# A change to a kernel

A Trainium2 kernel in Tile. Each change is traced through the code before it is run; then its result is given, and at the end why.

## The reference

~~~python
import math
import jax, jax.numpy as jnp
from jax import lax
import numpy as np
D_MODEL = 1024
BATCH = 1
SEQ = 1024
DEPTH = 2
N_A_LAYERS = DEPTH // 2
N_B_LAYERS = DEPTH - N_A_LAYERS
A_HEADS = 8
A_HEAD_DIM = D_MODEL // A_HEADS // 2
B_HEADS = 16
B_HEAD_DIM = D_MODEL // B_HEADS
D_FF = 2816
CONV_WIDTH = 3
N_BUCKETS = 32
MAX_DISTANCE = 128
Q_BLOCK = 128
RMS_EPS = 1e-6
SUBLN_EPS = 1e-5
NEG_INF = -1e30
kernel_name = "yoco_diffattn_fox_convffn"
def rms_norm(x, gain, eps=RMS_EPS):
    xf = x.astype(jnp.float32)
    y = xf * lax.rsqrt(jnp.mean(xf * xf, axis=-1, keepdims=True) + eps)
    return (y * gain.astype(jnp.float32)).astype(x.dtype)
def t5_bucket(dist):
    max_exact = N_BUCKETS // 2
    d = jnp.maximum(dist, 0)
    log_ratio = jnp.log(jnp.maximum(d, 1).astype(jnp.float32) / max_exact) / math.log(MAX_DISTANCE / max_exact)
    large = jnp.minimum(max_exact + (log_ratio * (N_BUCKETS - max_exact)).astype(jnp.int32), N_BUCKETS - 1)
    return jnp.where(d < max_exact, d, large)
def lambda_init_fn(layer_idx):
    return 0.8 - 0.6 * math.exp(-0.3 * layer_idx)
def diff_attention(x, w_qkv, w_o, lam_q1, lam_k1, lam_q2, lam_k2, subln_g, rel_bias, lambda_init):
    B, S, _ = x.shape
    qkv = x @ w_qkv
    nq = 2 * A_HEADS * A_HEAD_DIM
    q, k, v = jnp.split(qkv, [nq, 2 * nq], axis=-1)
    q = q.reshape(B, S, A_HEADS, 2, A_HEAD_DIM).astype(jnp.float32) * (A_HEAD_DIM ** -0.5)
    k = k.reshape(B, S, A_HEADS, 2, A_HEAD_DIM).astype(jnp.float32)
    v = v.reshape(B, S, A_HEADS, 2 * A_HEAD_DIM).astype(jnp.float32)
    lam = (jnp.exp(jnp.sum(lam_q1.astype(jnp.float32) * lam_k1.astype(jnp.float32)))
           - jnp.exp(jnp.sum(lam_q2.astype(jnp.float32) * lam_k2.astype(jnp.float32)))
           + lambda_init)
    outs = []
    for i in range(S // Q_BLOCK):
        q0 = i * Q_BLOCK
        k_end = q0 + Q_BLOCK
        dist = jnp.arange(q0, k_end)[:, None] - jnp.arange(k_end)[None, :]
        bias = jnp.moveaxis(rel_bias[t5_bucket(dist)].astype(jnp.float32), -1, 0)
        logits = jnp.einsum('bqhcd,bkhcd->bchqk', q[:, q0:k_end], k[:, :k_end]) + bias[None, None]
        logits = jnp.where(dist >= 0, logits, NEG_INF)
        p = jax.nn.softmax(logits, axis=-1)
        attn = p[:, 0] - lam * p[:, 1]
        outs.append(jnp.einsum('bhqk,bkhe->bqhe', attn, v[:, :k_end]))
    o = jnp.concatenate(outs, axis=1)
    o = rms_norm(o, subln_g, SUBLN_EPS) * (1.0 - lambda_init)
    return o.reshape(B, S, A_HEADS * 2 * A_HEAD_DIM).astype(x.dtype) @ w_o
def shared_kv(h, kv_norm, w_kvf, b_f):
    B, S, _ = h.shape
    kvf = rms_norm(h, kv_norm) @ w_kvf
    k, v, f_logit = jnp.split(kvf, [B_HEADS * B_HEAD_DIM, 2 * B_HEADS * B_HEAD_DIM], axis=-1)
    k = k.reshape(B, S, B_HEADS, B_HEAD_DIM).astype(jnp.float32)
    v = v.reshape(B, S, B_HEADS, B_HEAD_DIM).astype(jnp.float32)
    log_f = jax.nn.log_sigmoid(f_logit.astype(jnp.float32) + b_f.astype(jnp.float32))
    c = jnp.cumsum(log_f, axis=1)
    return k, v, jnp.transpose(c, (0, 2, 1))
def forgetting_attention(x, w_q, w_o, k, v, c):
    B, S, _ = x.shape
    q = (x @ w_q).reshape(B, S, B_HEADS, B_HEAD_DIM).astype(jnp.float32) * (B_HEAD_DIM ** -0.5)
    outs = []
    for i in range(S // Q_BLOCK):
        q0 = i * Q_BLOCK
        k_end = q0 + Q_BLOCK
        dist = jnp.arange(q0, k_end)[:, None] - jnp.arange(k_end)[None, :]
        decay = c[:, :, q0:k_end, None] - c[:, :, None, :k_end]
        logits = jnp.einsum('bqhd,bkhd->bhqk', q[:, q0:k_end], k[:, :k_end]) + decay
        logits = jnp.where(dist >= 0, logits, NEG_INF)
        p = jax.nn.softmax(logits, axis=-1)
        outs.append(jnp.einsum('bhqk,bkhd->bqhd', p, v[:, :k_end]))
    o = jnp.concatenate(outs, axis=1)
    return o.reshape(B, S, B_HEADS * B_HEAD_DIM).astype(x.dtype) @ w_o
def conv_ffn(x, w_in, conv_w, conv_b, w_out):
    u = x @ w_in
    u = lax.conv_general_dilated(u, conv_w[:, None, :].astype(u.dtype), window_strides=(1,),
                                 padding=[(CONV_WIDTH - 1, 0)],
                                 dimension_numbers=('NWC', 'WIO', 'NWC'),
                                 feature_group_count=2 * D_FF) + conv_b
    gate, val = jnp.split(u, 2, axis=-1)
    return (jax.nn.gelu(gate) * val) @ w_out
def setup_inputs(seed: int = 0) -> dict:
    key = jax.random.key(seed)
    ks = iter(jax.random.split(key, 32))
    nrm = lambda shape, s: jax.random.normal(next(ks), shape, jnp.float32) * s
    gain = lambda shape: 1.0 + nrm(shape, 0.05)
    D, F = D_MODEL, D_FF
    return {
        "x": nrm((BATCH, SEQ, D), 1.0),
        "rel_bias": nrm((N_BUCKETS, A_HEADS), 0.2),
        "a_norm_pre": gain((N_A_LAYERS, D)),
        "a_norm_post": gain((N_A_LAYERS, D)),
        "a_w_qkv": nrm((N_A_LAYERS, D, 3 * 2 * A_HEADS * A_HEAD_DIM), D ** -0.5),
        "a_lam_q1": nrm((N_A_LAYERS, A_HEAD_DIM), 0.1),
        "a_lam_k1": nrm((N_A_LAYERS, A_HEAD_DIM), 0.1),
        "a_lam_q2": nrm((N_A_LAYERS, A_HEAD_DIM), 0.1),
        "a_lam_k2": nrm((N_A_LAYERS, A_HEAD_DIM), 0.1),
        "a_subln": gain((N_A_LAYERS, 2 * A_HEAD_DIM)),
        "a_w_o": nrm((N_A_LAYERS, 2 * A_HEADS * A_HEAD_DIM, D), D ** -0.5),
        "kv_norm": gain((D,)),
        "w_kvf": jnp.concatenate([nrm((D, 2 * B_HEADS * B_HEAD_DIM), D ** -0.5),
                                  nrm((D, B_HEADS), 0.1 * D ** -0.5)], axis=-1),
        "b_f": 3.0 + nrm((B_HEADS,), 0.1),
        "b_norm_pre": gain((N_B_LAYERS, D)),
        "b_norm_post": gain((N_B_LAYERS, D)),
        "b_w_q": nrm((N_B_LAYERS, D, B_HEADS * B_HEAD_DIM), D ** -0.5),
        "b_w_o": nrm((N_B_LAYERS, B_HEADS * B_HEAD_DIM, D), D ** -0.5),
        "ffn_norm_pre": gain((DEPTH, D)),
        "ffn_norm_post": gain((DEPTH, D)),
        "ffn_w_in": nrm((DEPTH, D, 2 * F), D ** -0.5),
        "ffn_conv_w": nrm((DEPTH, CONV_WIDTH, 2 * F), CONV_WIDTH ** -0.5),
        "ffn_conv_b": nrm((DEPTH, 2 * F), 0.02),
        "ffn_w_out": nrm((DEPTH, F, D), F ** -0.5),
    }
def reference(x, rel_bias, a_norm_pre, a_norm_post, a_w_qkv, a_lam_q1, a_lam_k1, a_lam_q2, a_lam_k2,
              a_subln, a_w_o, kv_norm, w_kvf, b_f, b_norm_pre, b_norm_post, b_w_q, b_w_o,
              ffn_norm_pre, ffn_norm_post, ffn_w_in, ffn_conv_w, ffn_conv_b, ffn_w_out):
    h = x
    for l in range(DEPTH):
        if l < N_A_LAYERS:
            a = diff_attention(rms_norm(h, a_norm_pre[l]), a_w_qkv[l], a_w_o[l],
                               a_lam_q1[l], a_lam_k1[l], a_lam_q2[l], a_lam_k2[l],
                               a_subln[l], rel_bias, lambda_init_fn(l))
            h = h + rms_norm(a, a_norm_post[l])
        else:
            if l == N_A_LAYERS:
                k_sh, v_sh, c_sh = shared_kv(h, kv_norm, w_kvf, b_f)
            j = l - N_A_LAYERS
            a = forgetting_attention(rms_norm(h, b_norm_pre[j]), b_w_q[j], b_w_o[j], k_sh, v_sh, c_sh)
            h = h + rms_norm(a, b_norm_post[j])
        f = conv_ffn(rms_norm(h, ffn_norm_pre[l]), ffn_w_in[l], ffn_conv_w[l], ffn_conv_b[l], ffn_w_out[l])
        h = h + rms_norm(f, ffn_norm_post[l])
    return h
_drawn_inputs = setup_inputs
def setup_inputs(seed=0):
    import zlib
    import numpy as np
    out = dict(_drawn_inputs(seed))
    spreads = {}
    factors = {'a_lam_q1': 8.0, 'b_norm_pre': 3.897}
    for name, (base, spread) in spreads.items():
        noise = np.random.default_rng([zlib.crc32(name.encode()), seed]).standard_normal(out[name].shape)
        drawn = base * np.exp(spread * noise) if base else spread * noise
        out[name] = __import__('jax').numpy.asarray(drawn.astype(out[name].dtype))
    for name, factor in factors.items():
        out[name] = (out[name] * factor).astype(out[name].dtype)
    return out
~~~

## The kernel

This version passes the check below. Parts that the changes do not touch are left out, as marked.

~~~python
import math
from contextlib import ExitStack
import concourse.bass as bass
import concourse.tile as tile
from concourse import mybir
from concourse._compat import with_exitstack
F32 = mybir.dt.float32
F32R = mybir.dt.float32r
BF16 = mybir.dt.bfloat16
AF = mybir.ActivationFunctionType
ALU = mybir.AluOpType
P = 128
D = 1024
S = 1024
NB = S // P
HALF = 512
HA = 8
HB = 16
FF = 2816
NJ = FF // P
EPS = 1e-6
SUB_EPS = 1e-5
LAM0 = 0.8 - 0.6 * math.exp(0.0)
NBUF = {"x": 16, "wr": 2, "w": 8, "t": 28}
class Weights:
    def __init__(self, k, reqs):
        self.k, self.reqs = k, reqs
        self.used = self.loaded = self.split = self.gains = 0
        self.raw, self.done = {}, {}
    def load(self, n):
        while self.loaded < min(n, len(self.reqs)):
            ap, gain, shape = self.reqs[self.loaded]
            size = shape[0] * shape[1]
            t = self.k.tile("wr", tag="wr")
            self.k.nc.sync.dma_start(out=t[:, :size], in_=ap)
            self.raw[self.loaded] = t
            self.loaded += 1
            self.gained(self.loaded - 1)
    def gained(self, n):
        while self.gains < n:
            _, gain, shape = self.reqs[self.gains]
            if gain is not None:
                v = self.raw[self.gains][:, :shape[0] * shape[1]].rearrange("p (a b) -> p a b", a=shape[0])
                self.k.nc.gpsimd.tensor_tensor(
                    out=v, in0=v, in1=gain.unsqueeze(2).to_broadcast([P, shape[0], shape[1]]), op=ALU.mult
                )
            self.gains += 1
    def coming(self):
        if self.used < len(self.reqs):
            self.make(self.used + (2 if self.reqs[self.used][2][0] == 4 else 1))
    def make(self, n):
        self.load(n)
        self.gained(min(n, len(self.reqs)))
        while self.split < min(n, len(self.reqs)):
# ... lines 55 to 58 left out
            hi, lo = (self.k.tile(n, F32R, tag="x" if len(shape) == 3 else "w") for n in ("wh", "wl"))
# ... lines 60 to 66 left out
    def next(self, ahead=0, far=2):
        i = self.used
        self.used += 1
        self.make(i + 1)
        self.load(i + 1 + far)
        self.make(i + 1 + ahead)
        return self.done.pop(i)
class Kernel:
    def __init__(self, tc, ctx, a, out):
        self.tc, self.nc, self.a, self.out = tc, tc.nc, a, out
        self.const = ctx.enter_context(tc.tile_pool(name="const", bufs=1))
        self.stat = ctx.enter_context(tc.tile_pool(name="stat", bufs=2))
        self.pools = {k: ctx.enter_context(tc.tile_pool(name=k, bufs=n)) for k, n in NBUF.items()}
        self.dram = ctx.enter_context(tc.tile_pool(name="dram", bufs=1, space=bass.MemoryType.DRAM))
        psum = ctx.enter_context(tc.tile_pool(name="ps", bufs=1, space=bass.MemoryType.PSUM))
        self.ps = psum.tile([P, 8 * HALF], F32, name="ps")
        self.n = 0
        self.mlast = [6, 7]
        self.held = None
    def tile(self, name, dt=F32, shape=None, tag="t"):
        self.n += 1
        shape = shape or [P, 4 * (256 + HB) if tag in ("w", "wr") else D]
        return self.pools[tag].tile(shape, dt, tag=tag, name=f"{name}{self.n}")
    def small(self, shape, name, dt=F32):
        return self.const.tile(shape, dt, name=name)
    def bank(self, b, n=HALF):
        return self.ps[:, b * HALF:b * HALF + n]
    def mbank(self, hold=False):
        b = next(b for b in self.mlast if b != self.held)
        self.used_bank(b)
        if hold:
            self.held = b
        return b
    def used_bank(self, b):
        self.mlast.remove(b)
        self.mlast.append(b)
    def setup(self):
        nc, a = self.nc, self.a
        self.gain = self.small([P, 5, 8], "gain")
        self.ident = self.small([P, P], "ident")
        self.mask = self.small([P, P], "mask")
        self.mhalf = self.small([P, 8], "mhalf")
        self.subg = self.small([P, 1], "subg")
        self.cconst = self.small([P, HA], "cconst")
        self.neglam = self.small([P, 1], "neglam")
        nc.vector.memset(self.mhalf, -0.5)
    def setup_more(self):
# ... lines 114 to 117 left out
        lt = self.tile("lam")
        for i, n in enumerate(("lam_q1", "lam_k1", "lam_q2", "lam_k2")):
            nc.sync.dma_start(out=lt[:, i * 64:(i + 1) * 64], in_=a[n].to_broadcast([P, 64]))
        ls = self.stat.tile([P, 4], F32, tag="lam", name="lams")
# ... lines 122 to 132 left out
    def bias_table(self):
# ... lines 134 to 137 left out
        hotr = self.tile("hotr", F32R)
        nc.vector.tensor_copy(out=hotr[0:33, :384], in_=hot[0:33, :384])
        wide = [self.tile("rbw", F32R, [P, HA, P]) for _ in range(2)]
# ... lines 141 to 143 left out
        self.stages = [self.tile("stage") for _ in range(4)]
# ... lines 145 to 153 left out
    def bias_store(self):
        self.rep = self.dram.tile([P, HA * 384], F32, name="rep")
        for q, stage in enumerate(self.stages):
            self.nc.sync.dma_start(out=self.rep[:, q * 768:(q + 1) * 768], in_=stage[:, :768])
        self.stages = None
    def strip(self, h):
        nc = self.nc
        t = self.tile("strip")
        nc.vector.tensor_copy(out=t[:, :768], in_=self.cconst[:, h:h + 1].to_broadcast([P, 768]))
        nc.sync.dma_start(
            out=t[:, 768:], in_=bass.AP(self.rep.tensor, self.rep.offset + 127 + h * 384, [[HA * 384 - 1, P], [1, 256]])
        )
        return t
    def rstd(self, out, ss, n, eps):
        nc = self.nc
        nc.gpsimd.tensor_scalar(out=out, in0=ss, scalar1=1.0 / n, scalar2=eps, op0=ALU.mult, op1=ALU.add)
        nc.gpsimd.tensor_tensor(out=out, in0=out, in1=self.mhalf[:, :out.shape[1]], op=ALU.pow)
    def square(self, src, ss, junk):
        return self.nc.scalar.activation(out=junk, in_=src, func=AF.Square, accum_out=ss)
    def transposes(self, xs, half, kcs, banks, gain):
        nc = self.nc
        for i, kc in enumerate(kcs):
# ... lines 176 to 180 left out
            if half == 0:
                if kc == 0:
                    self.xh, self.xl = [], []
                self.xh.append(self.tile("xh", F32R, tag=self.x_tag))
                self.xl.append(self.tile("xl", F32R, tag=self.x_tag))
# ... lines 186 to 190 left out
            else:
                g = self.gain[:, gain, kc:kc + 1]
                self.turned = nc.scalar.activation(out=hi, in_=self.bank(b), func=AF.Copy, scale=g)
                nc.vector.scalar_tensor_tensor(
                    out=lo, in0=self.bank(b), scalar=g, in1=hi, op0=ALU.mult, op1=ALU.subtract
                )
    def load_post(self, gpost):
        g = self.tile("gpost")
        self.nc.sync.dma_start(out=g, in_=gpost.to_broadcast([P, D]))
        return g
    def sweep_source(self, n):
        nc = self.nc
        half, j = divmod(2 * self.sourced, n)
        self.sourced += 1
        if half > 1:
            return
        for jj in (j, j + 1):
            src = self.source(half, jj)
            s = self.tile("src", F32R, [P, 2, HALF])
            nc.scalar.copy(out=s[:, 0], in_=src)
            nc.vector.tensor_tensor(out=s[:, 1], in0=src, in1=s[:, 0], op=ALU.subtract)
            self.parts.append(s)
# ... lines 213 to 233 left out
    def pump(self):
        if self.later:
            self.later.pop(0)()
    def flush(self):
        while self.later:
            self.later.pop(0)()
    def make_post(self, gpost_ap, h_in, h_out, final):
        nc = self.nc
        g = self.load_post(gpost_ap)
        st = self.stat.tile([P, 8, 4], F32, tag="post", name="post")
# ... lines 244 to 246 left out
        def old(tb):
            if tb < NB and tb not in hold:
                t = self.tile("hold")
                nc.sync.dma_start(out=t, in_=h_in[tb * P:(tb + 1) * P, :])
                hold[tb] = t
        def end(ps):
            tb = NB - 1
            self.flush()
            f, h = self.tile("f"), hold.pop(tb)
            half = [slice(0, HALF), slice(HALF, D)]
            ss, r = st[:, tb, 2:4], st[:, tb, 1:2]
            junk = self.tile("junk")
# ... lines 259 to 269 left out
        def post(tb, ps):
            if final and tb == NB - 1:
                return end(ps)
            f = self.tile("f")
# ... lines 274 to 290 left out
                    def third():
                        nc.vector.tensor_scalar(out=f, in0=h, scalar1=st[:, tb, 3:4], scalar2=None, op0=ALU.mult)
                        self.xs[tb] = f
# ... lines 294 to 296 left out
    def early(self, gain, t, banks=(0, 2, 4)):
        b0, b1, b2 = banks
        if t == 1:
            self.transposes([self.xs[i] for i in range(4)], 0, (0, 1), (b0, b0 + 1), gain)
        if t == 2:
            self.transposes([self.xs[i] for i in range(4)], 0, (2, 3), (b1, b1 + 1), gain)
        if t == 3:
            self.flush()
            self.transposes([self.xs[i] for i in range(4)], 0, (4, 5, 6, 7), (b2, b2 + 1, b0, b0 + 1), gain)
            self.second_half = lambda banks: self.transposes(
                [self.xs[i] for i in range(4, 8)], 1, range(8), banks, gain
            )
    def sweeps_begin(self, source, n, gpost, h_in, h_out, final):
        self.source, self.sourced, self.parts = source, 0, []
        self.sweep_post = self.make_post(gpost, h_in, h_out, final)
        self.sweep_source(n)
    def sweeps(self, n, gain, final):
        self.sweep(n, 0, self.sweep_post)
        self.x_tag = "x"
        self.sweep(n, 1, self.sweep_post, None if final else lambda t: self.early(gain, t))
        self.flush()
    def output_plan(self, gpost, h_in, h_out, gain, n, per):
# ... lines 319 to 321 left out
        def begin():
            self.mlast = [4, 5]
            o["post"] = self.make_post(gpost, h_in, h_out, False)
        def weight():
            o["w"].append(self.w.next(far=1))
        at = lambda step, *f: self.todo.setdefault(step, []).extend(f)
        first = n - per
        at(first, begin)
        for k in range(8):
            at(first + k * per // 8, weight)
        for tb in range(4):
            at(first + per // 4, lambda tb=tb: self.out_load(tb, 0, 6))
        eng = nc.gpsimd if per == NB else nc.vector
        at(first + 3 * per // 8, lambda: self.out_split(0, 0, 6, eng))
        for j in range(6):
            at(first + (3 + j) * per // 8, lambda j=j: self.out_mm(0, j, j + 1))
        at(n - 2, *[lambda tb=tb: self.out_load(tb, 6, 7) for tb in range(4)])
        for tb in range(1, 4):
            at(n - 2 + tb, lambda tb=tb: self.out_split(tb, 0, 6, nc.gpsimd))
        at(n + 4, *[lambda tb=tb: self.out_split(tb, 6, 7, nc.vector) for tb in range(4)])
        at(n + 4, *[lambda tb=tb: self.out_mm(tb, 0, 6) for tb in range(1, 4)])
        at(n + 4, *[lambda tb=tb: self.out_mm(tb, 6, 7) for tb in range(4)])
    def out_load(self, tb, c0, c1):
        r = self.out_state["raw"]
        if tb not in r:
            r[tb] = self.tile("oraw", shape=[P, 7, P])
        self.nc.sync.dma_start(
            out=r[tb][:, c0:c1], in_=self.o_dram[c0:c1, :, tb * P:(tb + 1) * P].rearrange("h p t -> p h t")
        )
    def out_split(self, tb, c0, c1, eng):
        nc, s = self.nc, self.out_state
        if tb not in s["part"]:
            s["part"][tb] = tuple(self.tile("o" + n, F32R, [P, 8, P], tag="w") for n in "hl")
        oh, ol = s["part"][tb]
        src = self.o_last[:, tb * P:(tb + 1) * P].unsqueeze(1) if c0 == 7 else s["raw"][tb][:, c0:c1]
        nc.scalar.copy(out=oh[:, c0:c1], in_=src)
        eng.tensor_tensor(out=ol[:, c0:c1], in0=src, in1=oh[:, c0:c1], op=ALU.subtract)
    def out_mm(self, tb, j0, j1):
        nc, s = self.nc, self.out_state
        oh, ol = s["part"][tb]
        b = 2 * ((tb + 3) % 4)
        for j in range(j0, j1):
            wh, wl = s["w"][j]
            for i, (o, wt) in enumerate(((oh, wh), (oh, wl), (ol, wh))):
                for c in range(2):
                    nc.tensor.matmul(
                        self.bank(b + c), o[:, j], wt[:, 0, c * HALF:(c + 1) * HALF],
                        start=j == 0 and i == 0, stop=j == 7 and i == 2,
                    )
# ... lines 371 to 391 left out
    def ffn(self, l, gpost, h_in, h_out, gain, final):
        nc = self.nc
        conv = self.const.tile([P, 2 * NJ, 4], F32, tag="conv", name=f"conv{l}")
        nc.sync.dma_start(out=conv, in_=self.a["conv"][l])
        g_dram = self.dram.tile([2, NJ, P, HALF], F32, name=f"g{l}")
# ... lines 397 to 399 left out
        def weights(j):
            if j == NJ:
                self.w.make(self.w.used + 2)
            if j < NJ and j not in w_t:
                w_t[j] = [self.w.next(far=1), self.w.next(far=2)]
        def sums(j):
            t = [self.tile("ws", F32R, [P, 2, 4, P]) for _ in range(4)]
            op = nc.gpsimd.tensor_tensor
            for i in range(2):
                g, v = w_t[j][0][i], w_t[j][1][i]
                a11, a12, a21, a22 = g[:, 0:4], g[:, 4:8], v[:, 0:4], v[:, 4:8]
                s1, s2, s3, s4 = (x[:, i] for x in t)
                op(out=s1, in0=a21, in1=a22, op=ALU.add)
                op(out=s2, in0=s1, in1=a11, op=ALU.subtract)
                op(out=s3, in0=a11, in1=a21, op=ALU.subtract)
                op(out=s4, in0=a12, in1=s2, op=ALU.subtract)
            s_t[j] = t
        def token_sums(eng, i, kcs):
            x = (self.xh, self.xl)[i]
            for kc in kcs:
                b11, b12 = (x[kc][:, c] for c in toks)
                b21, b22 = (x[kc + 4][:, c] for c in toks)
                t12, t34 = (self.tile("xs", F32R, [P, 2, HALF], tag="x") for _ in range(2))
# ... lines 423 to 429 left out
        def products(j, v, half):
            wh, wl = w_t[j][v]
            b = 4 * (j % 2) + 2 * v + half
            for kc in range(8):
                for i, (w, x) in enumerate(((wh, self.xh), (wh, self.xl), (wl, self.xh))):
                    nc.tensor.matmul(
                        self.bank(b), w[:, kc], x[kc][:, toks[half]], start=kc == 0 and i == 0, stop=kc == 7 and i == 2
                    )
        def winograd(j):
# ... lines 439 to 442 left out
            e = self.tile("e", shape=[P, 2, HALF])
            f = self.tile("f", shape=[P, 2, HALF])
            x = lambda half, k0: ([self.xh[k0 + k][:, toks[half]] for k in range(4)],
                                  [self.xl[k0 + k][:, toks[half]] for k in range(4)])
            sw = lambda n: (s[n - 1][:, 0], s[n - 1][:, 1])
            tw = lambda n: [[t_c[i, k][n - 1] for k in range(4)] for i in range(2)]
            def low(o, w, b, start=False):
                n = 0
                for k in range(4):
                    for i in range(2):
                        nc.tensor.matmul(o, w[i][:, k], b[1 - i][k], start=start and n == 0, stop=n == 7, skip_group_check=not start)
                        n += 1
            def main(o, w, half, start=False):
                for k in range(8):
                    nc.tensor.matmul(
                        o, w[:, k], self.xh[k][:, toks[half]], start=start and k == 0, stop=k == 7,
                        skip_group_check=not start,
                    )
            g = (gh, gl)
            add = lambda out, a, b: nc.vector.tensor_tensor(out=out, in0=a, in1=b, op=ALU.add)
            low(c11, [t[:, 0:4] for t in g], x(0, 0), True)
            nc.scalar.copy(out=e[:, 0], in_=c11)
# ... lines 465 to 483 left out
        def act(j, v):
            ps = self.ps[:, (4 * (j % 2) + 2 * v) * HALF:(4 * (j % 2) + 2 * v) * HALF + S]
            cw = conv[:, 2 * j + v]
            y = self.tile("y")
            nc.scalar.activation(out=y, in_=ps, func=AF.Identity, scale=cw[:, 2:3], bias=cw[:, 3:4])
            for k in (1, 2):
                nc.vector.scalar_tensor_tensor(
# ... lines 491 to 502 left out
        def source(half, j):
            for jj in (j - j % 2, j - j % 2 + 2, j - j % 2 + 4):
                k = (half, jj) if jj < NJ else (half + 1, jj - NJ)
                if k[0] < 2 and k not in loaded:
                    loaded[k] = self.tile("g", shape=[P, 2, HALF])
                    nc.sync.dma_start(
                        out=loaded[k], in_=g_dram[k[0], k[1]:k[1] + 2].rearrange("j p c -> p j c")
                    )
            t = loaded[half, j - j % 2]
            return t[:, j % 2]
# ... lines 513 to 538 left out
    def qk_pieces(self, unit):
# ... lines 540 to 542 left out
        def piece(which, half, part):
# ... lines 544 to 561 left out
            if half == 0 and which == "q":
                made["QS"] = [self.tile("qs", F32R) for _ in range(2)]
            elif half == 0:
                made["KH"] = [self.tile("kh", F32R) for _ in range(2)]
                made["KL"] = self.tile("kl", F32R)
# ... lines 567 to 591 left out
            if half == 1:
                made.pop("w" + which)
        return {(which, half): [lambda which=which, half=half, part=part: piece(which, half, part) for part in (0, 1)]
                for which in "qk" for half in (0, 1)}
    def v_pieces(self, pair, layer_b):
# ... lines 597 to 601 left out
        def piece(tb):
            if tb == 0:
                made["w"] = [self.w.next(), self.w.next()]
                made["V"] = [self.tile("v", F32R) for _ in range(4)]
                if gates:
                    made["f"] = self.tile("f", shape=[P, NB, HB])
# ... lines 608 to 639 left out
            if tb == 7:
                made.pop("w")
                if gates:
                    self.forget_gates(made.pop("f"))
        return [lambda tb=tb: piece(tb) for tb in range(NB)]
    def sbank(self, i):
        n = 1 if i < 4 else 2
        b = self.sring + self.sring % n
        self.sring = (b + n) % 4
        return b % 4
    def scores(self, made, c, i, b):
        nc = self.nc
        w = P * (i + 1)
        up = slice(c * 64, c * 64 + 64)
        first = min(512, max(256, w)) if w != 640 else 384
        start = b * HALF + (HALF - first if w > HALF else 0)
        for n0, n1 in ((0, first), (first, w)) if w > HALF else ((0, first),):
            o = self.ps[:, start + n0:start + n1]
            q = slice(i * P, (i + 1) * P)
            nc.tensor.matmul(o, made["QS"][c][:, q], made["KH"][c][:, n0:n1], start=True, stop=False)
            nc.tensor.matmul(o, made["QS"][c][up, q], made["KL"][up, n0:n1], start=False, stop=True)
        return self.ps[:, start:start + w]
    def softmax(self, s, t, other, w, mn, l):
        nc = self.nc
        nc.vector.tensor_tensor_reduce(
            out=t[:, :w], in0=s, in1=other, scale=1.0, scalar=3e38, op0=ALU.add, op1=ALU.min, accum_out=mn
        )
        nc.scalar.activation(out=t[:, :w], in_=t[:, :w], func=AF.Exp, scale=-1.0, bias=mn, accum_out=l)
    def turn(self, p, i, pt):
        nc = self.nc
        col = (i % 2) * P
        for j0 in range(0, i + 1, 4):
            n = min(4, i + 1 - j0)
            self.trot = (self.trot + 1) % 2
            b = 4 + self.trot
            for j in range(n):
                nc.tensor.transpose(
                    self.ps[:, b * HALF + j * P:b * HALF + (j + 1) * P], p[:, (j0 + j) * P:(j0 + j + 1) * P], self.ident
                )
            sg = j0 // 4
            if (0, sg) not in pt:
                pt[0, sg] = self.tile("pth", F32R, [P, 4, 256])
                pt[1, sg] = self.tile("ptl", F32R, [P, 4, 256])
            src = self.bank(b, n * P).rearrange("p (j q) -> p j q", j=n)
            hi, lo = (pt[x, sg][:, 0:n, col:col + P] for x in (0, 1))
            with self.tc.high_priority(50):
                nc.scalar.copy(out=hi, in_=src)
                nc.vector.tensor_tensor(out=lo, in0=src, in1=hi, op=ALU.subtract)
        if i % 2 == 0:
            j = i + 1
            for x in (0, 1):
                nc.gpsimd.tensor_scalar(
                    out=pt[x, j // 4][:, j % 4, 0:P], in0=self.ident, scalar1=0.0, scalar2=1.0,
                    op0=ALU.mult, op1=ALU.mult,
                )
    def row(self, cols, where):
        self.nc.sync.dma_start(out=where.rearrange("a (t p) -> p (a t)", p=P), in_=cols)
    def start_pieces(self, layer_b):
        v = self.v_pieces(0, layer_b)
        qk = self.qk_pieces(0)
        if not layer_b:
            with self.tc.issue_after(self.squared.ins):
                v[0]()
            with self.tc.issue_after(self.turned.ins):
                self.norm_second()
        for t in range(0 if layer_b else 1, 4):
            v[t]()
        for which in "qk":
            for f in qk[which, 0]:
                f()
        self.second_half((0, 1, 2, 3, 4, 5))
        for t in range(4, 8):
            v[t]()
        for which in "qk":
            for f in qk[which, 1]:
                f()
    def plan(self, n_steps, start, layer_b):
        out = {}
        last = -1
        per = n_steps // 4
        pre = 4 if layer_b else 0
        for p in range(4):
            f = []
            for u in (2 * p + 1, 2 * p + 2):
                if u < 8:
                    f.append((u, None))
            if p < 3:
                f.append((None, p + 1))
            for i in range(8 * len(f)):
                u, v = f[i // 8]
                k = 24 * p + i
                if k < pre:
                    step = -1
                elif k < 72:
                    step = start + (k - pre) * 3 * per // (72 - pre)
                else:
                    step = 3 * per + (k - 72) * per // 16
                last = max(last, step)
                out.setdefault(last, []).append((u, v, i % 8))
        made = {}
        def emit(step):
            for u, v, i in out.get(step, []):
                if (u, v) not in made:
                    if u is None:
                        made[u, v] = self.v_pieces(v, layer_b)
                    else:
                        qk = self.qk_pieces(u)
                        made[u, v] = [x for which in "qk" for half in (0, 1) for x in qk[which, half]]
                made[u, v][i]()
        return emit
    def go(self, n_steps, start, layer_b, front, turn, pv):
        fill = self.plan(n_steps, start, layer_b)
        fill(-1)
        n = 0
        while n < n_steps + 3 or any(k >= n for k in self.todo):
            self.step = n
            front(n)
            due = 0 <= n - 3 < n_steps and n % 2 == 0
            if layer_b and due:
                pv(n - 3)
            if 0 <= n - 2 < n_steps:
                turn(n - 2)
            if not layer_b and due:
                pv(n - 3)
            fill(n)
            for f in self.todo.pop(n, []):
                f()
            n += 1
    def after(self, steps, f):
        self.todo.setdefault(self.step + steps, []).append(f)
    def attention_a(self, h1):
        a = self.a
        self.units, self.values = {}, {}
        self.trot = self.sring = 0
        self.o_dram = self.dram.tile([HA, P, S], F32, name="o_a")
        self.r_dram = self.dram.tile([HA, S], F32, name="r_a")
        self.start_pieces(False)
        with self.tc.issue_after(self.loaded.ins), self.tc.issue_after(self.scaled.ins):
            self.setup_more()
        self.strips = {0: self.strip(0)}
        self.state = {}
        self.output_plan(a["a_norm_post"], a["x"], h1, 1, HA * NB, NB)
        self.go(HA * NB, 2, False, self.a_front, self.a_turn, self.a_pv)
    def a_front(self, n):
        if 0 <= n - 1 < HA * NB:
            self.a_combine(n - 1)
        if n >= HA * NB:
            return
        u, i = divmod(n, NB)
        w = P * (i + 1)
        if i == 0:
            self.state[u] = {"st": self.stat.tile([P, 6, 8], F32, tag="sta", name="sta"), "strip": self.strips.pop(u), "p": {}}
        if i == 6 and u + 1 < HA:
            self.strips[u + 1] = self.strip(u + 1)
        s = self.state[u]
        st = s["st"]
        p = []
        for c in range(2):
            sc = self.scores(self.units[u], c, i, self.sbank(i))
            t = self.tile("p")
            self.softmax(sc, t, s["strip"][:, S - w:], w, st[:, 2 + c, i:i + 1], st[:, c, i:i + 1])
            p.append(t)
        s["p"][i] = p
        if i == NB - 1:
            self.units.pop(u)
            s.pop("strip")
    def a_combine(self, n):
        nc = self.nc
        u, i = divmod(n, NB)
        s = self.state[u]
        w = P * (i + 1)
        st = s["st"]
        p0, p1 = s["p"][i]
        r = st[:, 4, i:i + 1]
        nc.vector.reciprocal(out=r, in_=st[:, 1, i:i + 1])
        nc.vector.scalar_tensor_tensor(
            out=r, in0=r, scalar=self.neglam, in1=st[:, 0, i:i + 1], op0=ALU.mult, op1=ALU.mult
        )
        nc.vector.scalar_tensor_tensor(out=p0[:, :w], in0=p1[:, :w], scalar=r, in1=p0[:, :w], op0=ALU.mult, op1=ALU.add)
        s["p"][i] = p0
    def a_turn(self, n):
        u, i = divmod(n, NB)
        s = self.state[u]
        if i % 2 == 0:
            s["pt", i // 2] = {}
        self.turn(s["p"].pop(i), i, s["pt", i // 2])
    def a_pv(self, n):
        nc = self.nc
        u, i = divmod(n, NB)
        s = self.state[u]
        g = i // 2
        if g == 0:
            s["o"] = self.tile("o")
        b = self.mbank()
        o = self.bank(b, 256)
        v = self.values[u // 2]["V"]
        for j in range(2 * g + 2):
            c = (j % 4) * 256 + (u % 2) * P
            vh, vl = v[j // 4][:, c:c + P], v[2 + j // 4][:, c:c + P]
            ph, pl = s["pt", g][0, j // 4][:, j % 4], s["pt", g][1, j // 4][:, j % 4]
            for k, (x, y) in enumerate(((vh, ph), (vh, pl), (vl, ph))):
                nc.tensor.matmul(o, x, y, start=j == 0 and k == 0, stop=j == 2 * g + 1 and k == 2)
        nc.scalar.copy(out=s["o"][:, g * 256:(g + 1) * 256], in_=o)
        s.pop(("pt", g))
        if g == 3:
            if u % 2 == 1:
                self.values.pop(u // 2)
            self.after(1, lambda: self.a_norm(u))
    def a_norm(self, u):
        nc = self.nc
        s = self.state[u]
        st, sq = s["st"], self.tile("sq")
        for half in (0, 1):
            b = self.mbank()
            for t in range(4):
                k = 4 * half + t
                nc.tensor.transpose(
                    self.ps[:, b * HALF + t * P:b * HALF + (t + 1) * P], s["o"][:, k * P:(k + 1) * P], self.ident
                )
            nc.scalar.activation(out=sq[:, half * HALF:(half + 1) * HALF], in_=self.bank(b), func=AF.Square)
        nc.vector.reduce_sum(out=st[:, 4], in_=sq.rearrange("p (t d) -> p t d", t=NB), axis=mybir.AxisListType.X)
        nc.vector.scalar_tensor_tensor(
            out=st[:, 2], in0=st[:, 0], scalar=SUB_EPS, in1=st[:, 0], op0=ALU.mult, op1=ALU.mult
        )
        nc.vector.scalar_tensor_tensor(
            out=st[:, 2], in0=st[:, 4], scalar=1.0 / P, in1=st[:, 2], op0=ALU.mult, op1=ALU.add
        )
        nc.gpsimd.tensor_tensor(out=st[:, 3], in0=st[:, 2], in1=self.mhalf, op=ALU.pow)
        self.row(st[:, 3], self.r_dram[u:u + 1, :])
        r = self.tile("r")
        nc.sync.dma_start(out=r, in_=self.r_dram[u:u + 1, :].to_broadcast([P, S]))
        def scale():
            o = s.pop("o")
            nc.vector.scalar_tensor_tensor(out=o, in0=o, scalar=self.subg, in1=r, op0=ALU.mult, op1=ALU.mult)
            if u == HA - 1:
                self.o_last = o
            else:
                nc.sync.dma_start(out=self.o_dram[u], in_=o)
            self.state.pop(u)
        self.after(2, scale)
    def forget_gates(self, f):
        nc, a = self.nc, self.a
        n = NB * HB
        t = self.tile("fg", shape=[P, 8, n])
        z, e, u, l, q, c, bf = (t[:, i] for i in range(7))
        tri = self.tile("tri")
        nc.sync.dma_start(out=tri[:, :256], in_=a["tri"])
        nc.sync.dma_start(out=bf[:, :HB], in_=a["b_f"].to_broadcast([P, HB]))
        by = lambda x: x.rearrange("p (t h) -> p t h", h=HB)
        nc.vector.tensor_tensor(out=by(z), in0=f, in1=bf[:, :HB].unsqueeze(1).to_broadcast([P, NB, HB]), op=ALU.add)
        nc.vector.scalar_tensor_tensor(out=e, in0=z, scalar=-1.0, in1=z, op0=ALU.mult, op1=ALU.max)
        nc.scalar.activation(out=e, in_=e, func=AF.Exp, scale=-1.0)
        nc.vector.tensor_scalar(out=u, in0=e, scalar1=1.0, scalar2=None, op0=ALU.add)
        nc.scalar.activation(out=l, in_=u, func=AF.Ln)
        nc.vector.scalar_tensor_tensor(out=e, in0=u, scalar=-1.0, in1=e, op0=ALU.add, op1=ALU.subtract)
        nc.vector.reciprocal(out=u, in_=u)
        nc.vector.tensor_tensor(out=e, in0=e, in1=u, op=ALU.mult)
        nc.vector.tensor_tensor(out=l, in0=e, in1=l, op=ALU.subtract)
        nc.vector.scalar_tensor_tensor(out=l, in0=z, scalar=0.0, in1=l, op0=ALU.min, op1=ALU.add)
        nc.vector.memset(q[:, :HB], 0.0)
        for tb in range(1, NB):
            nc.vector.tensor_tensor(
                out=q[:, tb * HB:(tb + 1) * HB], in0=q[:, (tb - 1) * HB:tb * HB], in1=l[:, (tb - 1) * HB:tb * HB],
                op=ALU.add,
            )
        self.gates_later = lambda: self.gates_sum(t, tri)
    def gates_sum(self, t, tri):
        nc = self.nc
        n = NB * HB
        z, e, u, l, q, c, bf = (t[:, i] for i in range(7))
        o = self.bank(4, n)
        nc.tensor.matmul(o, tri[:, 0:P], l, start=True, stop=False)
        nc.tensor.matmul(o, tri[:, P:2 * P], q, start=False, stop=True)
        self.ccol = self.small([P, NB, HB], "ccol")
        nc.vector.tensor_copy(out=self.ccol.rearrange("p t h -> p (t h)"), in_=o)
        self.ncol = self.small([P, NB, HB], "ncol")
        nc.vector.tensor_scalar(out=self.ncol, in0=self.ccol, scalar1=-1.0, scalar2=None, op0=ALU.mult)
        nc.tensor.transpose(self.bank(5, P), self.ccol.rearrange("p t h -> p (t h)"), self.ident)
        nc.vector.tensor_copy(out=c, in_=self.bank(5, P))
        self.c_dram = self.dram.tile([HB, S], F32, name="c")
        nc.sync.dma_start(out=self.c_dram.rearrange("h (t p) -> t h p", p=P), in_=c)
    def crow(self, h):
        t = self.tile("crow")
        self.nc.sync.dma_start(out=t, in_=self.c_dram[h:h + 1, :].to_broadcast([P, S]))
        return t
    def attention_b(self, h2, h3):
        a = self.a
        self.units, self.values = {}, {}
        self.trot = self.sring = 0
        self.o_dram = self.dram.tile([HB // 2, P, S], F32, name="o_b")
        self.r_dram = self.dram.tile([HB, S], F32, name="r_b")
        self.start_pieces(True)
        self.gates_later()
        self.crows = {0: self.crow(0)}
        self.state = {}
        self.output_plan(a["b_norm_post"], h2, h3, 2, HB * NB, 2 * NB)
        self.go(HB * NB, 2, True, self.b_front, self.b_turn, self.b_pv)
    def b_front(self, n):
        nc = self.nc
        if n >= HB * NB:
            return
        h, i = divmod(n, NB)
        u, c = divmod(h, 2)
        w = P * (i + 1)
        if i == 0:
            if c == 0:
                self.state[u] = {"p": {}}
            self.state[u]["st", c] = self.stat.tile([P, 3, 8], F32, tag="stb", name="stb")
            self.state[u]["crow"] = self.crows.pop(h)
        if i == 4 and h + 1 < HB:
            self.crows[h + 1] = self.crow(h + 1)
        s = self.state[u]
        st = s["st", c]
        t = self.tile("p")
        ct = self.ccol[:, i, h:h + 1]
        if i > 0 and h >= HB - 2:
            nc.scalar.activation(
                out=t[:, :w - P], in_=s["crow"][:, :w - P], func=AF.Identity, bias=self.ncol[:, i, h:h + 1]
            )
        elif i > 0:
            nc.vector.tensor_scalar(
                out=t[:, :w - P], in0=s["crow"][:, :w - P], scalar1=ct, scalar2=None, op0=ALU.subtract
            )
        nc.vector.scalar_tensor_tensor(
            out=t[:, w - P:w], in0=s["crow"][:, w - P:w], scalar=ct, in1=self.mask, op0=ALU.subtract, op1=ALU.add
        )
        sc = self.scores(self.units[u], c, i, self.sbank(i))
        self.softmax(sc, t, t[:, :w], w, st[:, 1, i:i + 1], st[:, 0, i:i + 1])
        s["p"][c, i] = t
        if i == NB - 1:
            s.pop("crow")
            if c == 1:
                self.units.pop(u)
    def b_turn(self, n):
        h, i = divmod(n, NB)
        s = self.state[h // 2]
        if i % 2 == 0:
            s["pt", i // 2] = {}
        self.turn(s["p"].pop((h % 2, i)), i, s["pt", i // 2])
    def b_pv(self, n):
        nc = self.nc
        h, i = divmod(n, NB)
        u, c = divmod(h, 2)
        g = i // 2
        s = self.state[u]
        if g == 0 and c == 0:
            s["o"] = self.tile("o")
        b = self.mbank()
        o = self.bank(b, 256)
        v = self.values[u // 2]["V"]
        hh = 2 * (u % 2) + c
        for j in range(2 * g + 2):
            vv = v[j // 2][:, (j % 2) * 512 + hh * P:(j % 2) * 512 + (hh + 1) * P]
            for k in range(2):
                nc.tensor.matmul(
                    o, vv, s["pt", g][k, j // 4][:, j % 4], start=j == 0 and k == 0, stop=j == 2 * g + 1 and k == 1
                )
        out = s["o"][c * 64:c * 64 + 64, g * 256:(g + 1) * 256]
        t = self.tile("lo")
        nc.scalar.copy(out=t[0:64, :256], in_=o[64:128])
        nc.vector.tensor_tensor(out=out, in0=o[0:64], in1=t[0:64, :256], op=ALU.add)
        s.pop(("pt", g))
        if g == 3:
            st = s.pop(("st", c))
            nc.vector.reciprocal(out=st[:, 2], in_=st[:, 0])
            self.row(st[:, 2], self.r_dram[h:h + 1, :])
            if c == 1:
                if u % 2 == 1:
                    self.values.pop(u // 2)
                self.after(1, lambda: self.b_scale(u))
    def b_scale(self, u):
        nc = self.nc
        r = self.tile("r")
        for c in range(2):
            h = 2 * u + c
            nc.sync.dma_start(out=r[c * 64:c * 64 + 64], in_=self.r_dram[h:h + 1, :].to_broadcast([64, S]))
        def scale():
            o = self.state.pop(u)["o"]
            nc.vector.tensor_tensor(out=o, in0=o, in1=r, op=ALU.mult)
            if u == HB // 2 - 1:
                self.o_last = o
            else:
                nc.sync.dma_start(out=self.o_dram[u], in_=o)
        self.after(2, scale)
    def requests(self):
        a = self.a
        whole = (8, P)
        kvg, bg = self.gain[:, 3], self.gain[:, 4]
        r = []
        def qk(w, base, u, gain_q, gain_k):
            r.append((w["q"][u], gain_q, whole))
            r.append((w["k"][u], gain_k, whole))
        def v(t, p, gain):
            for c in range(2):
                g = None if gain is None else gain[:, 4 * c:4 * c + 4]
                r.append((t[2 * p + c], g, (4, 256)))
        def attention(q, k, vt, gq, gk, forget):
            w = {"q": q, "k": k}
            if forget is None:
                v(vt, 0, gk)
            else:
                for c in range(2):
                    r.append((forget[c], gk[:, 4 * c:4 * c + 4], (4, 256 + HB)))
            qk(w, 0, 0, gq, gk)
            for p in range(4):
                for u in (2 * p + 1, 2 * p + 2):
                    if u < 8:
                        qk(w, 0, u, gq, gk)
                if p < 3:
                    v(vt, p + 1, gk)
        def out(w, shared):
            for j in range(8):
                r.append((w[j], None, (1, D, 1 if shared and j % 2 == 0 else 0)))
        def ffn(l):
            for j in range(NJ):
                for g in range(2):
                    r.append((a["ffn_in"][l, 2 * j + g], None, whole))
            for _ in range(2):
                for j in range(NJ):
                    r.append((a["ffn_out"][l, j], None, (1, D)))
        attention(a["a_q"], a["a_k"], a["a_v"], None, None, None)
        out(a["a_o"], False)
        ffn(0)
        attention(a["b_q"], a["b_k"], a["b_v"], bg, kvg, a["b_fg"])
        out(a["b_o"], True)
        ffn(1)
        return r
    def first(self):
        nc, a = self.nc, self.a
        st = self.stat.tile([P, 8, 4], F32, tag="post", name="first")
        self.xs = {}
        self.x_tag = "x"
        self.w = Weights(self, self.requests())
        raw = {}
        def load(tb):
            raw[tb] = self.tile("xraw")
            return nc.sync.dma_start(out=raw[tb], in_=a["x"][tb * P:(tb + 1) * P, :])
        def norm(tbs):
            for tb in tbs:
                last = self.square(raw[tb], st[:, tb, 0:1], self.tile("junk"))
                self.rstd(st[:, tb, 1:2], st[:, tb, 0:1], D, EPS)
            for tb in tbs:
                t = raw[tb]
                self.scaled = nc.vector.tensor_scalar(out=t, in0=t, scalar1=st[:, tb, 1:2], scalar2=None, op0=ALU.mult)
                self.xs[tb] = t
            return last
        self.rb = self.tile("rb")
        self.hot = self.tile("hot")
# ... lines 1088 to 1102 left out
        def second(banks):
            self.transposes([self.xs[i] for i in range(4, 8)], 1, range(8), banks, 0)
        self.norm_second = lambda: norm(range(4, 8))
        self.second_half = second
    def run(self):
# ... lines 1108 to 1110 left out
        h1 = self.dram.tile([S, D], F32, name="h1")
        h2 = self.dram.tile([S, D], F32, name="h2")
        h3 = self.dram.tile([S, D], F32, name="h3")
# ... lines 1114 to 1120 left out
def trunk_kernel(ctx: ExitStack, tc: tile.TileContext, a, out):
    Kernel(tc, ctx, a, out).run()
def _onehot(np):
    t = np.zeros((33, 384), np.float32)
    for n in range(384):
        d = 255 - n
        if d < 0:
            t[32, n] = 1e30
        elif d < 16:
            t[d, n] = 1.0
        else:
            t[min(16 + int(math.log(d / 16) / math.log(8) * 16 + 1e-9), 31), n] = 1.0
    return t
def _tiles(np, w, width, parts):
    n = w.shape[1] // width
    t = w.reshape(parts, 8 // parts, 128, n, width).transpose(3, 0, 2, 1, 4)
    return np.ascontiguousarray(t.reshape(n * parts, 128, (8 // parts) * width))
def _layout(np, x):
    col = lambda v: v.reshape(8, 128).T
    qkv, kvf, w_in = x["a_w_qkv"][0], x["w_kvf"], x["ffn_w_in"]
    i = np.arange(128)
# ... lines 1142 to 1169 left out
def kernel(**inputs):
# ... lines 1171 to 1178 left out
    for name, a in laid.items():
        arrays[f"in_{name}_dram"] = a
        args[name] = nc.dram_tensor(f"in_{name}_dram", a.shape, _mybir.dt.from_np(a.dtype), kind="ExternalInput").ap()
    out = nc.dram_tensor("out_0_dram", (1024, 1024), _mybir.dt.float32, kind="ExternalOutput").ap()
# ... lines 1183 to 1187 left out
~~~

## The check

Each version is built for the chip and then run in the instruction-level simulator with its race detector on. The run must end, and the outputs must be finite and agree with the reference within bounds. A version can fail by a data race, a semaphore race, a deadlock, NaN or inf, wrong values, a read of memory that it has not written, or a refusal by the build. The simulator fills memory that was never written with NaN and refuses most reads of bytes that still belong to an earlier tile. Tile gives a tile its slot at its first write; tiles of one tag take their slots in the order in which the code first writes them, while other ready work may be reordered; a deadlock over slots is found when the kernel is built.

## Change 1, to the kernel above

~~~diff
--- before.py
+++ after.py
@@ -876,7 +876,7 @@
             else:
                 nc.sync.dma_start(out=self.o_dram[u], in_=o)
             self.state.pop(u)
-        self.after(2, scale)
+        self.after(1, scale)
     def forget_gates(self, f):
         nc, a = self.nc, self.a
         n = NB * HB
~~~

### Trace

1. The diff has one hunk. The text after it is `def forget_gates`, so the edited line is the last of `a_norm`: `self.after(2, scale)` becomes `self.after(1, scale)`. It moves the emission of `scale` one step earlier for each unit u of the first attention layer. Touched: the tag "t" tiles `o` and `r`, the store to `o_dram[u]`, `self.o_last` for u = 7, and `self.state.pop(u)`. No shape, bank, tag or operand changes. The similar line in `b_scale` is untouched.

2. Step numbers. `go` calls `pv(n - 3)` on even n, so the last group (i = 7, index 8u+7) runs at step 8u+10. There `self.after(1, lambda: self.a_norm(u))` places `a_norm` at 8u+11. `scale` was at 8u+13 and is now at 8u+12. First unit: 10, 11, 12. Middle, u = 3: 34, 35, 36. Last, u = 7: 66, 67, 68.

3. Is `self.state[u]` still wanted at or after step 8u+12? `a_front` for u ends at step 8u+7, `a_combine` at 8u+8, `a_turn` at 8u+9 and `a_pv` at 8u+10. `a_norm` takes `s = self.state[u]` at 8u+11. In step 8u+12 the todo list runs after front, turn, pv and fill, and those work on u+1. `s.pop("o")` finds the entry made by `s["o"] = self.tile("o")` at g = 0. No KeyError arises.

4. Does `scale` read `r` or `o` before they are written? `r` is first written by `nc.sync.dma_start(out=r, in_=self.r_dram[u:u + 1, :].to_broadcast([P, S]))` inside `a_norm`, which is emitted before `scale`. The chain is the pow on GpSimd, the `row` store, the load of `r`, then the Vector multiply. The two DMAs share a queue, and the Trainium skill, on DMA engines, says that alone does not order a read of what an earlier DMA wrote; a completion wait is needed. Here both sides go through the tile `r_dram`, and Tile generates that wait from the tracked access. The distance in steps was never the ordering, so shortening it removes no wait.

5. In-place write of `o`: the transposes in `a_norm` read `s["o"]`, and `scale` writes `out=o`. This is a write after a read on one tile, emitted in the same order as before; Tile puts the semaphore between TensorE and Vector.

6. Could slots of tag "t" (28) deadlock? `scale` allocates no tile. It holds the final read of `r`, and for u < 7 the store it emits is the last use of `o`. Emitting both a step earlier places their releases ahead of one more step's tiles, so the number live at any point falls or stays. The Vector multiply waits only on instructions emitted in `a_norm` or earlier, and for its data the sync store waits only on that multiply. Every new wait for data still points backwards in code order, so no cycle appears. For u = 7, `self.o_last` keeps `o` live just as before.

7. Consumers of `o_dram`. In `output_plan`, n = 64, per = 8 and first = 56. `out_load(tb, 0, 6)` is at step 58; the store for u = 5 moves from 53 to 52. `out_load(tb, 6, 7)` is at 62; the store for u = 6 moves from 61 to 60. Both producers are still emitted before the readers.

8. Does the last unit collide with the list already at step 68? `at(n + 4, ...)` filled todo[68] with the splits and `out_mm` for j up to 6. `a_norm` at step 67 appends `scale` through `setdefault(...).append`, so it runs after them, and key 68 has not been popped yet. Those entries use c0 = 0 or 6 and read `raw`; none takes the c0 == 7 branch that reads `o_last`. `output_rest` is left out, so its use of `o_last` is not visible, but `o_last` is set inside `go`.

9. Does ending `go` sooner lose anything? The loop runs while `n < 67` or a todo key remains, so step 68 runs and step 69 disappears. At 69 `a_front` returned at once, turn and pv were out of range, and the plan's last filling step is 24 + 7·8//16 = 27. Only `scale` lived there.

10. Weighing: the riskiest access is the multiply's read of `r` one step sooner after its DRAM round trip; the tracked dependence on `out=r` closes it. The cost may be a Vector stall, not a fault. The forecast is a pass.

Verdict before the run: it passes the check (chance of passing: 96 in 100).

### Result

The version passed the check.

## Why change 1 passed

A near version produced NaN or inf:

~~~text
NonfiniteError: o_a_250 has 16384 nan elements, 100%
~~~

From that version to this one:

~~~diff
--- before.py
+++ after.py
@@ -845,5 +845,5 @@
             if u % 2 == 1:
                 self.values.pop(u // 2)
-            self.after(2, lambda: self.a_norm(u))
+            self.after(1, lambda: self.a_norm(u))
     def a_norm(self, u):
         nc = self.nc
@@ -877,5 +877,5 @@
                 nc.sync.dma_start(out=self.o_dram[u], in_=o)
             self.state.pop(u)
-        self.after(2, scale)
+        self.after(1, scale)
     def forget_gates(self, f):
         nc, a = self.nc, self.a
~~~

The tightest spot is head 6's round trip through `o_dram`. `output_plan` fixes `out_load(tb, 6, 7)` at step `n - 2`, which is 62. For u = 6 the last `a_pv` runs at step 58. The two lines `self.after(1, lambda: self.a_norm(u))` and `self.after(1, scale)` then put `a_norm` at 59 and `scale`, with its store to `o_dram[u]`, at 60, so the store is emitted two steps before the load.

In the near version both delays are 2, so `scale` for u = 6 also falls in step 62. The plan filled `todo[62]` before `go` began and `after` appends, so the four loads are emitted ahead of the store and read DRAM that nothing has written. The message fits: `o_a` is the name of `o_dram`, and 16384 = 128 × 128 is one head by one token block, all NaN. It does not print the head; that it is head 6 is likely, since head 5 would be stored at step 54, before its load at 58.

The deciding rule comes from the code: the emission order set by `todo`. Tile tracks dependences on accesses already traced, so it cannot make a load wait for a store emitted later. Change 1 widens this margin from one step (61) to two.

On a chip. No chip run of this version is shown, and a pass in the simulator leaves that open.

The trace in hindsight. The forecast was right. Step 7 decided it: it places the store for u = 6 at 60 and the load at 62, and both recount correctly. Step 10 calls the read of `r` the riskiest, but the near run broke at step 7's pair.

False steps, all harmless:
- Step 9, "24 + 7·8//16 = 27": `plan` has `per = n_steps // 4` = 16, so the last filling step is 48 + 7·16//16 = 55. It is still before 69.
- Step 3, front, turn, pv and fill "work on u+1": at step 12 (u = 0) `fill` emits pieces of unit 2 and of value pair 1. It does not touch `self.state`.
- Step 8, "Those entries use c0 = 0 or 6 and read `raw`": the only splits in `todo[68]` are `out_split(tb, 6, 7, nc.vector)`, with c0 = 6; the splits with c0 = 0 are at steps 59 and 63 to 65, and the `out_mm` entries read `s["part"]`, not `raw`. None takes the c0 == 7 branch, so the conclusion stands.

The pass settles the doubts over `r`, the slots and `o_last`; for `o_last`, step 8 leaned on the left-out `output_rest`.

To carry over. When a change moves a store in a step-scheduled plan, compute the step of each store and of the load fixed at an absolute step, and for equal steps check the order within that step's list.
